# A change to a kernel

A Trainium2 kernel in Tile. Each change is traced through the code before it is run; then its result is given, and at the end why.

## The inputs

From the reference program:

~~~python
D_MODEL = 1024
BATCH = 1
SEQ = 256
DEPTH = 2
N_MIXERS = 4
N_MEM = 256
EPS = 1e-6
NEG = -1e30
D_FF = ((8 * D_MODEL // 3 + 255) // 256) * 256
POOL_WINDOWS = (2, 4, 8, 16)
POOL_GROUP = D_MODEL // len(POOL_WINDOWS)
NSA_HEADS = 16
NSA_KV_HEADS = 4
NSA_HEAD_DIM = D_MODEL // NSA_HEADS
NSA_CMP_BLOCK = 32
NSA_CMP_STRIDE = 16
NSA_SEL_BLOCK = 64
NSA_N_SELECT = 16
NSA_WINDOW = 512
NSA_CMP_HIDDEN = 4 * NSA_HEAD_DIM
NSA_Q_BLOCK = 64
NSA_KV_WIDTH = NSA_KV_HEADS * NSA_HEAD_DIM
NSA_FORCE = 1e4
NSA_IN_WIDTH = D_MODEL + 6 * NSA_KV_WIDTH + 3 * NSA_HEADS
GLA_HEADS = 4
GLA_DK = D_MODEL // 2 // GLA_HEADS
GLA_DV = D_MODEL // GLA_HEADS
GLA_GATE_RANK = 16
GLA_TAU = 16.0
GLA_CHUNK = 64
GLA_IN_WIDTH = 2 * GLA_HEADS * GLA_DK + 2 * GLA_HEADS * GLA_DV + GLA_GATE_RANK
CONV_WIDTH = 31
XATTN_HEADS = 4
XATTN_HEAD_DIM = D_MODEL // XATTN_HEADS
F32 = jnp.float32
DEPTH_2 = 1
HEAD_DIM = 64
DIFF_HEADS = 4
DIFF_V_DIM = 2 * HEAD_DIM
DSA_HEADS = 4
DSA_LATENT = 128
def setup_inputs(seed=0):
    out = dict(first_inputs(seed))
    for name, value in second_inputs(seed + 1).items():
        if name != "x":
            out[name + "_2"] = value
    return out
def setup_inputs(seed=0):
    import zlib
    import numpy as np
    out = dict(_drawn_inputs(seed))
    spreads = {}
    factors = {'ffn1_norm': 3.989,
     'mix_norm': 3.039,
     'xattn_norm': 8.0,
     'mem_norm': 8.0,
     'ffn2_norm': 5.268,
     'pool_b': 2.711,
     'norm_mix_2': 4.531,
     'gate_b_2': 8.0,
     'diff_lambda_2': 6.101,
     'diff_subln_2': 8.0,
     'dsa_kv_norm_2': 8.0,
     'norm_mlp_2': 3.582}
    for name, (base, spread) in spreads.items():
        noise = np.random.default_rng([zlib.crc32(name.encode()), seed]).standard_normal(out[name].shape)
        drawn = base * np.exp(spread * noise) if base else spread * noise
        out[name] = __import__('jax').numpy.asarray(drawn.astype(out[name].dtype))
    for name, factor in factors.items():
        out[name] = (out[name] * factor).astype(out[name].dtype)
    return out
~~~

## The kernel

This version passes the check below. Parts that the changes do not touch are left out, as marked.

~~~python
import math
from contextlib import ExitStack, contextmanager, nullcontext
import concourse.bass as bass
import concourse.tile as tile
from concourse import mybir
from concourse.masks import make_causal_mask, make_identity
F32 = mybir.dt.float32
F32R = mybir.dt.float32r
I32 = mybir.dt.int32
AF = mybir.ActivationFunctionType
ALU = mybir.AluOpType
AX = mybir.AxisListType
P = 128
S = 256
D = 1024
KT = D // P
F1 = 2816
F2 = 4096
EPS = 1e-6
NEG = -1e30
LAM_INIT = 0.8 - 0.6 * math.exp(-0.3 * 0)
class Slab:
    def __init__(self, n, parts):
        self.n, self.parts = n, parts
    def __call__(self, k, c=slice(None)):
        return [w[:, k % self.n, c] for w in self.parts[k // self.n]]
    def tile(self, k, m):
        return self(k, slice(m * P, (m + 1) * P))
class Net:
    def __init__(self, ctx, tc, a, out):
        self.tc, self.nc, self.a, self.out = tc, tc.nc, a, out
        pool = lambda name, bufs, **kw: ctx.enter_context(tc.tile_pool(name=name, bufs=bufs, **kw))
        self.cst = pool("cst", 1)
        self.wp = pool("wp", 3)
        self.ac = pool("ac", 1)
        self.tp = None
        self.pm = pool("pm", 4, space=bass.MemoryType.PSUM)
        self.dp = pool("dp", 1, space=bass.MemoryType.DRAM)
        self.pool = pool
        self.uid = 0
        self.fillers = []
    def name(self, s):
        self.uid += 1
        return f"{s}_{self.uid}"
    def tmp(self, shape, dtype=F32, tag="t", bufs=None, pool=None):
        kw = {} if bufs is None else {"bufs": bufs}
        return (pool or self.tp).tile(shape, dtype, tag=tag, name=self.name(tag), **kw)
    def psum(self, pool=None, tag="ps"):
        return (pool or self.pm).tile([P, 512], F32, tag=tag, name=self.name(tag))
    @contextmanager
    def phase(self, name, banks=0):
        was = self.tp
        with self.tc.tile_pool(name=self.name(name), bufs=2) as self.tp:
            if banks:
                with self.banks(banks) as pa:
                    yield pa
            else:
                yield None
        self.tp = was
    @contextmanager
    def banks(self, n):
        with self.tc.tile_pool(name=self.name("pa"), bufs=n, space=bass.MemoryType.PSUM) as pool:
            yield pool
    def fill(self, n=1):
        while n and self.fillers:
            try:
                next(self.fillers[0])
                n -= 1
            except StopIteration:
                self.fillers.pop(0)
    def hi(self, out, x, scale=None):
        if scale is None:
            return self.nc.scalar.copy(out, x)
        return self.nc.scalar.activation(out, x, AF.Copy, scale=scale)
    def lo(self, out, x, hi, scale=None):
        h = hi.bitcast(F32)
        if scale is None:
            return self.nc.vector.tensor_tensor(out, x, h, ALU.subtract)
        return self.nc.vector.scalar_tensor_tensor(out, x, scale, h, ALU.mult, ALU.subtract)
    @contextmanager
    def issue_after(self, *insts):
        with ExitStack() as ctx:
            for i in insts:
                ctx.enter_context(self.tc.issue_after(i.ins))
            yield
    def raw(self, src, shape):
        n = math.prod(shape)
        t = self.wp.tile([P, 2048], F32, tag="raw", name=self.name("raw"), bufs=4)[:, :n]
        pat = "p (a b) -> p a b"
        t = t.rearrange(pat, a=shape[0])
        if src is None:
            return t
        for p, k, ap in src if isinstance(src, list) else [(slice(None), slice(None), src)]:
            self.nc.sync.dma_start(t[p, k], ap)
        return t
    def slab(self, src, shape, perm=(None, None)):
        return self.split_slabs([self.raw(src, shape)], perm)[0]
    def split_slabs(self, raws, perm=(None, None), turn=1):
        rows = raws[0].shape[1]
        n = max(1, rows // 2)
        parts = [[self.halves(raw[:, i:i + n], *perm) for raw in raws] for i in range(0, rows, n)[::turn]]
        return [Slab(n, p) for p in zip(*parts[::turn])]
    def halves(self, raw, src=None, dst=None):
        a, b = raw.shape[1:]
        parts = []
        for t in ("wh", "wl"):
            w = self.wp.tile([P, 1024], F32R, tag=t, name=self.name(t), bufs=6)[:, :a * b]
            parts.append(w.rearrange("p (a b) -> p a b", a=a))
        wh, wl = parts
        if src is None:
            self.hi(wh, raw)
            self.lo(wl, raw, wh)
        else:
            for k in range(a):
                self.hi(dst(wh[:, k]), src(raw[:, k]))
                self.lo(dst(wl[:, k]), src(raw[:, k]), dst(wh[:, k]))
        return parts
    def mm3(self, out, w, x, start, stop, skip=True):
        mm = self.nc.tensor.matmul
        mm(out, w[0], x[0], start=start, stop=False, skip_group_check=skip)
        mm(out, w[0], x[1], start=False, stop=False, skip_group_check=skip)
        mm(out, w[1], x[0], start=False, stop=stop, skip_group_check=skip)
    def setup(self):
        nc, a, cst = self.nc, self.a, self.cst
        nat = self.wp.tile([P, 2, 2, 512], F32, tag="raw", name="x_rows", bufs=4)
# ... lines 126 to 129 left out
        self.ident = cst.tile([P, P], F32, name="ident")
        make_identity(nc, self.ident)
        self.ones = cst.tile([P, P], F32, name="ones")
        nc.vector.memset(self.ones, 1.0)
        nc.scalar.copy(cst.tile([P, 1], F32, name="first"), self.ones[:, :1])
        self.xT = cst.tile([P, KT, S], F32, name="xT")
        self.g = {}
        xs = self.pair(self.ac, KT, "xs")
        with self.phase("setup", 4) as px:
# ... lines 139 to 149 left out
            for h in range(2):
                for k in range(4 * h, 4 * h + 4):
                    g = self.g["ffn1_norm"][:, k:k + 1]
                    with self.issue_after(*last):
                        last = self.hi(xs[0][:, k], tiles[k], g), self.lo(xs[1][:, k], tiles[k], xs[0][:, k], g)
                with self.issue_after(*last):
                    parts.append([self.halves(raw[:, 4 * h:4 * h + 4]) for raw in raws])
            ws = [Slab(4, p) for p in zip(*parts)]
            for c, ps in enumerate(pss):
                k = c // 2 * 4 + c % 2
                nc.scalar.copy(self.xT[:, k:k + 3:2], ps.rearrange("p (t s) -> p t s", t=2))
        return xs, ws
    def first_slabs(self):
        win = self.a["ffn1_w_in"][0].rearrange("(k p) c -> p k c", p=P)
        raws = [self.raw(None, (KT, S)) for _ in range(2)]
        for v in (slice(0, 4), slice(4, KT)):
            for raw, f in zip(raws, (0, F1)):
                self.nc.sync.dma_start(raw[:, v], win[:, v, f:f + S])
        return raws
    def setup2(self):
        nc, a, cst = self.nc, self.a, self.cst
        v1 = ["mix_norm", "xattn_norm", "mem_norm", "ffn2_norm"]
        v2 = ["final_norm", "ada_b_2", "norm_mix_2", "norm_mlp_2", "norm_final_2", "diff_subln_2", "dsa_kv_norm_2", "c_2"]
# ... lines 173 to 175 left out
        yield
        for i, r in enumerate(rows):
            self.vector_columns(f"v{i + 1}", r)
        self.causal = cst.tile([P, S], F32, name="causal")
        nc.vector.memset(self.causal[:, :P], 0.0)
        make_causal_mask(nc, self.causal[:, P:], NEG)
        self.seen = cst.tile([P, 1], F32, name="seen")
        nc.gpsimd.affine_select(out=self.seen, in_=self.ones[:, :1], pattern=[[0, 1]], compare_op=ALU.is_ge,
                                fill=0.0, base=-31, channel_multiplier=1)
        self.cmask = cst.tile([P, 2, 15], F32, name="cmask")
        nc.vector.memset(self.cmask, 0.0)
        nc.gpsimd.affine_select(out=self.cmask, in_=self.cmask, pattern=[[P, 2], [-16, 15]],
                                compare_op=ALU.is_ge, fill=NEG, base=-31, channel_multiplier=1)
        self.bs = cst.tile([P, KT], F32, name="bs")
        nc.vector.tensor_tensor(self.bs, self.g["pool_b"], self.g["pool_scale"], ALU.mult)
        yield
    def load_rows(self, src, dst):
        nat = self.raw(src[0].rearrange("(r p) d -> p r d", p=P), (2, D))
        for k in range(KT):
            self.transpose2(dst[:, k], [nat[:, r, k * P:(k + 1) * P] for r in range(2)])
    def vector_rows(self, items, queue=None):
        rows = self.wp.tile([P, P], F32, tag="moda", name=self.name("vrows"), bufs=2)
        off = {}
        n = 0
        for key, ap in items:
            pat = "(r p) -> r p" if len(ap.shape) == 1 else "l (r p) -> (l r) p"
            flat = ap.rearrange(pat, p=P)
            m = flat.shape[0]
            (queue or self.nc.sync).dma_start(rows[n:n + m, :], flat)
            off[key] = (n, m)
            n += m
        return rows, off, n
    def vector_columns(self, nm, vr):
        rows, off, n = vr
        cols = self.cst.tile([P, n], F32, name=nm)
        ps = self.psum()
        self.nc.tensor.transpose(ps[:, :n], rows[:n, :], self.ident[:n, :n])
        self.nc.vector.tensor_copy(cols, ps[:, :n])
        for key, (o, m) in off.items():
            self.g[key] = cols[:, o:o + m]
    def transpose2(self, dst, srcs):
        ps = self.psum()
        n = len(srcs)
        for i, s in enumerate(srcs):
            self.nc.tensor.transpose(ps[:, i * P:(i + 1) * P], s, self.ident)
        self.nc.scalar.copy(dst, ps[:, :n * P])
    def pair(self, pool, n, tag, tags=None):
        tags = tags or (tag + "h", tag + "l")
        if tag == "xs" and pool is self.ac:
            return [self.wide(t, F32R)[:, :, :S] for t in tags]
        return [pool.tile([P, n, S], F32R, tag=t, name=self.name(t)) for t in tags]
    def wide(self, tag, dtype):
        return self.ac.tile([P, KT, S + 2], dtype, tag=tag, name=self.name(tag))
    def split(self, src, gain=None, tag="xs", pool=None, order=None):
        n = src.shape[1]
        xh, xl = self.pair(pool or self.ac, n, tag)
        for k in order or range(n):
            sc = None if gain is None else gain[:, k:k + 1]
            self.hi(xh[:, k], src[:, k], sc)
            self.lo(xl[:, k], src[:, k], xh[:, k], sc)
        return xh, xl
# ... lines 237 to 253 left out
    def squares(self, src, tags=None):
# ... lines 255 to 274 left out
    def row_rstd(self, sq, n, ps, eng=None):
        nc = self.nc
        for r in range(2):
            nc.tensor.matmul(ps[:, r:r + 1], sq[:, r * P:(r + 1) * P], self.ones[:, :1], start=True, stop=True)
        rn = self.tmp([P, 2], tag="rn")
        v = self.tmp([P, 2], tag="rv")
        eng = eng or nc.gpsimd
        nc.vector.tensor_scalar(v, ps[:, :2], 0.5 / n, 0.5 * EPS, ALU.mult, ALU.add)
        self.rsqrt(rn, v, eng)
        return rn
    def on_rows(self, out, rn):
        for r in range(2):
            self.nc.tensor.matmul(out[:, r * P:(r + 1) * P], rn[:, r:r + 1].broadcast_to([P, P]), self.ident,
                                  start=True, stop=True)
    def all_rstd(self, rn, ps):
        self.on_rows(ps[:, S:], rn)
        rb = self.tmp([P, S], tag="rb")
        self.nc.scalar.copy(rb, ps[:, S:])
        return rb
    def rstd(self, src, between=None):
        ps = self.psum()
        rn = self.row_rstd(self.squares(src), src.shape[1] * P, ps)
        if between:
            between()
        return self.all_rstd(rn, ps), rn
    def swiglu(self, w_in, w_out, gain, middle={}, after=0, first=None, cols=None):
        with self.phase("ffn", 4) as pa:
            return self._swiglu(pa, w_in, w_out, gain, middle, after, first, cols)
    def _swiglu(self, pa, w_in, w_out, gain, middle, after, first, cols):
# ... lines 304 to 310 left out
        def product(pss, ws, ks):
            for k in ks:
                for t, ps in enumerate(pss):
                    for hf in range(2):
                        self.mm3(ps[:, hf * S:(hf + 1) * S], ws[hf].tile(k, t), [x[:, k] for x in xs],
                                 start=(k == hf == 0), stop=(k == KT - 1))
        def evacuate(ps):
            gu = self.tmp([P, 2, S], tag="gu")
            nc.vector.tensor_tensor(gu, ps.rearrange("p (h s) -> p h s", h=2), rb2, ALU.mult)
            sg = self.tmp([P, S], tag="sg")
            nc.scalar.activation(sg, gu[:, 0], AF.Silu)
            h = self.tmp([P, S], tag="h")
            nc.vector.tensor_tensor(h, sg, gu[:, 1], ALU.mult)
            hh = self.tmp([P, S], F32R, tag="hh", bufs=6)
            hl = self.tmp([P, S], F32R, tag="hl", bufs=6)
            self.hi(hh, h)
            self.lo(hl, h, hh)
            return hh, hl
        def output(j, hs):
            wo = self.slab(wout[:, j * 2:j * 2 + 2, :], (2, D))
            last = j == nj - 1
            todo = [(t, m) for t in range(2) for m in range(KT)]
            if last:
                todo.sort(key=lambda z: z[1])
            for t, m in todo:
                self.mm3(acc[m // 2][:, (m % 2) * S:(m % 2 + 1) * S], wo.tile(t, m), hs[t],
                         start=(j == t == 0 and m % 2 == 0), stop=(last and t == 1))
                if last and t == 1 and cols:
                    tail(m)
# ... lines 340 to 369 left out
            def each(m):
                self.residual(acc, m, 0.5)
                put(m)
# ... lines 373 to 379 left out
    def residual(self, acc, m, scale=None):
        ps = acc[m // 2][:, (m % 2) * S:(m % 2 + 1) * S]
        x = self.xT[:, m]
        if scale is None:
            self.nc.vector.tensor_tensor(x, ps, x, ALU.add)
        else:
            self.nc.vector.scalar_tensor_tensor(x, ps, scale, x, ALU.mult, ALU.add)
    def sums(self, ps, cols, each, then=None):
        nc = self.nc
        n = cols.shape[2]
        pend = []
        def add():
            k, sq = pend.pop(0)
            for r in range(2):
                nc.tensor.matmul(ps[:, r * n:(r + 1) * n], sq[:, r * P:(r + 1) * P], cols[:, k],
                                 start=(k == r == 0), stop=(k == KT - 1), skip_group_check=True)
        def step(m):
            if m is None:
                while pend:
                    add()
                return
            each(m)
            sq = self.tmp([P, S], tag="sq1", bufs=4)
            nc.scalar.square(sq, self.xT[:, m])
            if then:
                then(m)
            pend.append((m, sq))
            if len(pend) > 2:
                add()
        return step
    def pool_mixer(self, gain, after=0):
        with self.phase("pool_mixer"):
            self._pool_mixer(gain, after)
    def _pool_mixer(self, gain, after):
        nc, a = self.nc, self.a
        rb, _ = self.rstd(self.xT, between=self.fill)
# ... lines 416 to 421 left out
        h = p = self.a1.tile([P, KT, S], F32, tag="qT", name="pool_h")
        split = {}
        w = self.slab(a["pool_w"][0].rearrange("g (k p) c -> p (g k) c", p=P), (KT, S))
        def product(g):
            ps = self.psum()
            for k in range(2):
                for m in range(2):
                    self.mm3(ps[:, m * S:(m + 1) * S], w.tile(2 * g + k, m), [z[:, k] for z in split[g]],
                             start=(k == m == 0), stop=(k == 1))
            for m in range(2):
                c = 2 * g + m
                y = self.tmp([P, S], tag="y")
                nc.scalar.activation(y, ps[:, m * S:(m + 1) * S], AF.Identity,
                                     bias=self.bs[:, c:c + 1], scale=self.g["pool_scale"][:, c:c + 1])
                nc.vector.tensor_tensor(self.xT[:, c], self.xT[:, c], y, ALU.add)
# ... lines 437 to 459 left out
    def memory(self):
        self.memT = self.a1.tile([P, KT, S], F32, tag="memT", name="memT")
        self.load_rows(self.a["mem"], self.memT)
        sq = self.squares(self.memT)
        yield
        ps = self.psum()
        rn = self.row_rstd(sq, D, ps)
        yield
        rb = self.all_rstd(rn, ps)
        for k in range(KT):
            self.nc.vector.tensor_tensor(self.memT[:, k], self.memT[:, k], rb, ALU.mult)
        yield
    def mem_kv(self, l):
# ... lines 473 to 477 left out
        self.kT = self.a1.tile([P, KT, S], F32, tag="kT", name=self.name("kT"))
        self.vN = self.a1.tile([P, 2, D], F32, tag="vN", name=self.name("vN"))
# ... lines 480 to 492 left out
    def col_tiles(self, ps, ws, xs, n=KT, c=0):
        for k in range(n):
            for m in range(2):
                self.mm3(ps[:, m * S:(m + 1) * S], ws.tile(k, c + m), [z[:, k] for z in xs],
                         start=(k == m == 0), stop=(k == n - 1))
    def row_tiles(self, ps, ws, xs):
        for k in range(KT):
            for r in range(2):
                self.mm3(ps[:, r * S:(r + 1) * S], [z[:, k, r * P:(r + 1) * P] for z in xs], ws(k),
                         start=(k == r == 0), stop=(k == KT - 1))
    def xattn(self, l):
        with self.phase("xattn", 4) as pa:
            self._xattn(pa, l)
    def _xattn(self, pa, l):
# ... lines 507 to 510 left out
        qh = self.a1.tile([P, KT, S], F32R, tag="qT", name=self.name("qT"))
# ... lines 512 to 516 left out
        def query_slabs(hs):
            return self.split_slabs([self.raw(wq[:, :, h * S:(h + 1) * S], (KT, S)) for h in hs],
                                    turn=-1 if order[0] else 1)
        def product(pss, wss, ks):
            for k in ks:
                for ws, ps in zip(wss, pss):
                    for m in range(2):
                        self.mm3(ps[:, m * S:(m + 1) * S], ws.tile(k, m), [x[:, k] for x in xs],
                                 start=(k == order[0] and m == 0), stop=(k == order[-1]))
        def two(tag):
            return [self.tmp([P, 2, S], F32R, tag=tag + z) for z in "hl"]
        def halves(dst, x):
            self.hi(dst[0], x)
            self.lo(dst[1], x, dst[0])
            return dst
        def put(h, ps):
            c = slice(2 * h, 2 * h + 2)
            halves((qh[:, c], ql[:, c]), ps.rearrange("p (t s) -> p t s", t=2))
        keys = []
        def key(h):
            keys.append(halves(two("k"), kT[:, 2 * h:2 * h + 2]))
        def head(h):
# ... lines 539 to 579 left out
            for t, m in todo:
                self.mm3(acc[m // 2][:, (m % 2) * S:(m % 2 + 1) * S], wo.tile(t, m), [o[:, t] for o in os],
                         start=(h == t == 0 and m % 2 == 0), stop=(h == 3 and t == 1))
        def between(n):
            if n == 0:
                product(pss[3:], last, order[2:])
                put(3, pss[3])
        for h in range(2):
            key(h)
        pss = [self.psum() for _ in range(4)]
# ... lines 590 to 607 left out
    def nsa(self, gain, after=0):
        with self.phase("nsa_t"):
            xs = self.split(self.xT, gain)
            sq = self.squares(self.xT)
            with self.tc.tile_pool(name="nsa", bufs=1) as ac:
                self._nsa(ac, xs, sq, after)
    def _nsa(self, ac, xs, sq, after):
        nc, a = self.nc, self.a
        w = a["nsa_w_in"][0].rearrange("(k p) c -> p k c", p=P)
        qT = self.a1.tile([P, KT, S], F32, tag="qT", name=self.name("qT"))
        kS = ac.tile([P, 2, 2, S], F32, tag="kS", name="kS")
        vS = ac.tile([P, 2, 2, S], F32, tag="vS", name="vS")
# ... lines 620 to 625 left out
        def queries(pq, kt):
            pss = [self.psum(pq) for _ in range(2)]
            for i in range(2):
                ws = self.slab(w[:, i * 4:(i + 1) * 4, kt * 512:(kt + 1) * 512], (4, 512), perm)
                for k in range(4):
                    for t in range(4):
                        self.mm3(pss[t // 2][:, (t % 2) * S:(t % 2 + 1) * S], ws.tile(k, t),
                                 [x[:, i * 4 + k] for x in xs], start=(i == k == 0 and t % 2 == 0),
                                 stop=(i == 1 and k == 3))
            return pss
        def put_queries(pss, kt):
            for i, ps in enumerate(pss):
                t = kt * 4 + i * 2
                nc.vector.tensor_tensor(qT[:, t:t + 2], ps.rearrange("p (t s) -> p t s", t=2), rb2, ALU.mult)
        def keys(i):
            c = D + 2 * S + i * 2 * S
            ws = self.slab(w[:, :, c:c + S], (KT, S))
            ps = self.psum()
            self.col_tiles(ps, ws, xs)
            nc.vector.tensor_tensor(kS[:, i], ps.rearrange("p (t s) -> p t s", t=2), rb2, ALU.mult)
        def values(i):
            c = D + 3 * S + i * 2 * S
            ws = self.slab(w[:, :, c:c + S], (KT, S))
            ps = self.psum()
            self.row_tiles(ps, ws, xs)
            for r in range(2):
                nc.scalar.activation(vS[:, i, r], ps[:, r * S:(r + 1) * S], AF.Copy, scale=rn[:, r:r + 1])
# ... lines 653 to 665 left out
        with self.banks(4) as pq, self.tc.tile_pool(name="nsa_cmp", bufs=1) as cp:
# ... lines 667 to 692 left out
        with self.tc.tile_pool(name="nsa_o", bufs=1) as op:
            self._nsa_out(op, after, qT, kS, vS, gate, pcT, vcB, soft)
    def _nsa_out(self, op, after, qT, kS, vS, gate, pcT, vcB, soft):
        nc, a = self.nc, self.a
        oh = self.a1.tile([P, KT, S], F32R, tag="memT", name="nsa_oh")
        ol = op.tile([P, KT, S], F32R, name="nsa_ol")
        with self.banks(2) as pa, self.tc.tile_pool(name="pb", bufs=2, space=bass.MemoryType.PSUM) as pb:
# ... lines 700 to 710 left out
    def nsa_compress(self, ac, w, xs, s, kcT, vcB):
        nc, a = self.nc, self.a
        ws = self.slab(w[:, :, D + s * S:D + (s + 1) * S], (KT, S))
        ps = self.psum()
        self.col_tiles(ps, ws, xs)
        yield
        c2 = ac.tile([P, 4, S], F32, tag="c2", name=self.name("c2"))
# ... lines 718 to 723 left out
        blk = ac.tile([P, 16, 4, 15], F32, tag="blk", name=self.name("blk"))
# ... lines 725 to 730 left out
        w1 = a["nsa_cmp_w1"][0, s].rearrange("(j p) c -> p j c", p=P)
        w1s = [self.raw(w1[:, i * 8:(i + 1) * 8, :], (8, S)) for i in range(2)]
        w2 = ac.tile([P, 2, 2, 64], F32, tag="w2", name=self.name("w2"))
        for i in range(2):
            nc.sync.dma_start(w2[:, :, i, :], a["nsa_cmp_w2"][0, s].rearrange("(k p) c -> p k c", p=P))
        ps = self.psum()
# ... lines 737 to 740 left out
        hid = ac.tile([P, 2, 4, 32], F32, tag="hid", name=self.name("hid"))
# ... lines 742 to 745 left out
        ps = self.psum()
# ... lines 747 to 762 left out
    def pipeline(units, between, turn=1):
        active = []
        for n, u in enumerate(list(units) + [None] * 8):
            if u is not None:
                active.append(u)
            elif not active:
                break
            active = [x for x in active[::turn] if next(x, x) is not x][::turn]
            between(n)
# ... lines 772 to 822 left out
        def between(n):
            next(soft, None)
            if n % 2 == 0:
                self.fill()
# ... lines 827 to 829 left out
    def nsa_compressed(self, qT, kcT, gate, pcT):
        nc = self.nc
        pqs = []
        for qt in range(2):
# ... lines 834 to 852 left out
            nc.vector.memset(pq, 0.0)
            smv = sm.rearrange("p (g r) -> p r g", g=4)[:, :, :, None].broadcast_to([P, 4, 4, 15])
            nc.vector.tensor_tensor(pq[:, :, :, :15], pc.rearrange("p (g r) n -> p r g n", g=4), smv, ALU.mult)
            pqs.append(pq)
            yield
        for qt in range(2):
# ... lines 859 to 863 left out
    def modulation(self):
        nc, a = self.nc, self.a
        cs = self.cst.tile([P, KT], F32, name="cs")
        nc.scalar.activation(cs, self.g["c_2"], AF.Silu)
        self.mod = self.cst.tile([P, 6, KT], F32, name="mod")
        mod = self.mod.rearrange("p a k -> p (a k)")
        w = a["ada_w_2"][0].rearrange("(k p) c -> p k c", p=P)
        part = self.cst.tile([P, 48, 4], F32, name="modp")
        for i in range(24):
            raw = self.raw(w[:, :, i * S:(i + 1) * S], (KT, S))
            acc = self.tmp([P, S], tag="moda")
            nc.vector.tensor_scalar_mul(acc, raw[:, 0], cs[:, 0:1])
            for k in range(1, KT):
                nc.vector.scalar_tensor_tensor(acc, raw[:, k], cs[:, k:k + 1], acc, ALU.mult, ALU.add)
            turned = self.tmp([P, 2, 4, 32], tag="modt")
            nc.vector.transpose(out=turned.rearrange("p t q j -> p (t q j)"), in_=acc)
            nc.vector.tensor_reduce(part[:, 2 * i:2 * i + 2], turned, AX.X, ALU.add)
            yield
        four = self.tmp([P, 32], tag="four", bufs=1)
        nc.vector.tensor_tensor(four, self.ident[:, :32], self.ident[:, 32:64], ALU.add)
        for q in (2, 3):
            nc.vector.tensor_tensor(four, four, self.ident[:, q * 32:(q + 1) * 32], ALU.add)
        ps = self.psum()
        for q in range(4):
            nc.tensor.matmul(ps[q * 32:(q + 1) * 32, :48], four, part[:, :, q], start=True, stop=True)
        nc.vector.tensor_tensor(mod, ps[:, :48], self.g["ada_b_2"], ALU.add)
        self.gain = self.cst.tile([P, 2, KT], F32, name="gain")
        for i, (n, c) in enumerate((("norm_mix_2", 1), ("norm_mlp_2", 4))):
            nc.vector.scalar_tensor_tensor(self.gain[:, i], self.mod[:, c], 1.0, self.g[n], ALU.add, ALU.mult)
        yield
    def lam(self):
        with self.phase("lam"):
            self._lam()
    def _lam(self):
        nc, a = self.nc, self.a
        dl = self.tmp([P, 4, 64], tag="dl", bufs=1)
        nc.scalar.dma_start(dl.rearrange("p a d -> p (a d)"),
                            a["diff_lambda_2"][0].rearrange("(o a) d -> o (a d)", o=1).broadcast_to([P, 256]))
        pr = self.tmp([P, 2, 64], tag="dlp", bufs=1)
        nc.vector.tensor_tensor(pr, dl[:, 0::2], dl[:, 1::2], ALU.mult)
        e = self.tmp([P, 2], tag="dle", bufs=1)
        nc.vector.tensor_reduce(e, pr, AX.X, ALU.add)
        nc.scalar.activation(e, e, AF.Exp)
        self.nlam = self.cst.tile([P, 1], F32, name="nlam")
        nc.vector.tensor_tensor(self.nlam, e[:, 1:2], e[:, 0:1], ALU.subtract)
        nc.vector.tensor_scalar_add(self.nlam, self.nlam, -LAM_INIT)
    def rel_bias(self):
        nc, a = self.nc, self.a
        rb = self.tmp([33, 12], tag="relb", bufs=1)
        nc.vector.memset(rb, NEG)
        nc.sync.dma_start(rb[:32], a["rel_bias_2"])
        for c in (0, 8):
            nc.vector.tensor_scalar_mul(rb[:, c:c + 4], rb[:, c:c + 4], 8.0)
        oh = self.tmp([33, 384], tag="oneh", bufs=1)
        nc.sync.dma_start(oh, a["onehot"])
        yield
        ps = self.psum()
        nc.tensor.matmul(ps[:12, :384], rb, oh, start=True, stop=True)
        row = self.tmp([12, 384], tag="brow", bufs=1)
        nc.vector.tensor_copy(row, ps[:12, :384])
        dram = self.dp.tile([12, 384], F32, name="bias_rows")
        nc.sync.dma_start(dram, row)
        self.bias = self.ab.tile([P, 12, S], F32, name="bias")
        yield
        for i in range(4):
            t = self.tmp([P, 3, S], tag="brev", bufs=1)
            src = bass.AP(tensor=dram.tensor, offset=dram.offset + i * 3 * 384, ap=[[1, P], [384, 3], [1, S]])
            nc.sync.dma_start(t, src)
            yield
            rev = bass.AP(tensor=t.tensor, offset=t.offset + S - 1, ap=[list(t.ap[0]), [S, 3], [-1, S]])
            nc.vector.tensor_copy(self.bias[:, i * 3:(i + 1) * 3], rev)
    def ahead(self, i, gain):
        xg = [self.wide("xs" + t, F32R) for t in "hl"]
        sh = self.mod[:, 3 * i, :, None].broadcast_to([P, KT, 2])
        self.hi(xg[0][:, :, S:], sh)
        self.lo(xg[1][:, :, S:], sh, xg[0][:, :, S:])
        def put(k):
            g = gain[:, k:k + 1]
            self.hi(xg[0][:, k, :S], self.xT[:, k], g)
            self.lo(xg[1][:, k, :S], self.xT[:, k], xg[0][:, k, :S], g)
        return xg, put
    def behind(self, pss, rb, n=P):
        nc = self.nc
        b = self.tmp([P, len(pss)], tag="shift")
        res = []
        for i, ps in enumerate(pss):
            nc.vector.tensor_copy(b[:n, i:i + 1], ps[:n, S:S + 1])
            t = self.tmp([P, S], tag="bhd", bufs=4)
            nc.vector.tensor_tensor(t[:n], ps[:n, :S], rb[:n], ALU.mult)
            res.append((t[:n], b[:n, i:i + 1]))
        return res
    def mix_columns(self):
        nc = self.nc
        fg = self.g["final_norm"]
        self.both = self.cst.tile([P, KT, 2], F32, name="both")
        nc.vector.memset(self.both, 1.0)
        nc.vector.tensor_tensor(self.both[:, :, 1], fg, fg, ALU.mult)
        self.fgg = self.cst.tile([P, KT], F32, name="fgg")
        nc.vector.tensor_tensor(self.fgg, fg, self.gain[:, 0], ALU.mult)
        return self.both
    def final_and_mix(self, ps, between):
        nc = self.nc
        v = self.tmp([P, 4], tag="fv")
        pv = ps[:, :4].rearrange("p (r j) -> p j r", r=2)
        nc.vector.tensor_scalar(v[:, :2], pv[:, 0], 0.5 / D, 0.5 * EPS, ALU.mult, ALU.add)
        nc.vector.tensor_scalar_mul(v[:, 2:], pv[:, 1], 0.5 / D)
        nc.vector.scalar_tensor_tensor(v[:, 2:], v[:, :2], EPS, v[:, 2:], ALU.mult, ALU.add)
        rn = self.tmp([P, 4], tag="frn")
        self.rsqrt(rn, v, nc.vector)
        between()
        rb = self.psum()
        self.on_rows(rb[:, :S], rn[:, 2:])
        self.on_rows(rb[:, S:], rn[:, :2])
        self.frb = self.a2.tile([P, 2, S], F32, name="frb")
        nc.scalar.copy(self.frb, rb.rearrange("p (j s) -> p j s", j=2))
        return self.frb[:, 0]
    def final_x(self):
        fg = self.g["final_norm"]
        for k in range(KT):
            self.nc.vector.scalar_tensor_tensor(self.xT[:, k], self.xT[:, k], fg[:, k:k + 1], self.frb[:, 1], ALU.mult, ALU.mult)
    def modulated(self, xs, i, rb, gain):
        nc = self.nc
        for k in range(KT):
            t = self.tmp([P, S], tag="un", bufs=3)
            nc.vector.scalar_tensor_tensor(t, self.xT[:, k], gain[:, k:k + 1], rb, ALU.mult, ALU.mult)
            sh = self.mod[:, 3 * i, k:k + 1]
            nc.scalar.activation(xs[0][:, k], t, AF.Identity, bias=sh)
            nc.vector.scalar_tensor_tensor(xs[1][:, k], t, sh, xs[0][:, k].bitcast(F32), ALU.add, ALU.subtract)
    def second_mixer(self, *sums):
        with self.tc.tile_pool(name="a2", bufs=1) as self.a2:
            gates, oA, oB, oC = self.second_attention(*sums)
            with self.phase("merge", 4) as pa:
                return self.merge(pa, gates, oA, oB, oC)
    def second_attention(self, sums, xg, tail):
        nc, a, a2 = self.nc, self.a, self.a2
        xs = self.pair(a2, KT, "xs2")
        w = a["w_in_2"][0].rearrange("(k p) c -> p k c", p=P)
        def proj(c0, dst, scale=1.0):
            ws = self.slab(w[:, :, c0:c0 + S], (KT, S))
            ps = self.psum()
            self.col_tiles(ps, ws, xs)
            nc.scalar.mul(dst, ps.rearrange("p (t s) -> p t s", t=2), scale)
        def nat(c0, dst):
            ws = self.slab(w[:, :, c0:c0 + S], (KT, S))
            ps = self.psum()
            self.row_tiles(ps, ws, xs)
            nc.scalar.copy(dst, ps.rearrange("p (r s) -> p r s", r=2))
        def gate(i):
            ws = self.slab(w[:, :, 3240 + i * S:3240 + (i + 1) * S], (KT, S))
            ps = self.psum()
            self.col_tiles(ps, ws, xs)
            for m in range(2):
                t = 2 * i + m
                nc.scalar.activation(gates[t // KT][:, t % KT], ps[:, m * S:(m + 1) * S], AF.Sigmoid,
                                     bias=self.g["gate_b_2"][:, t:t + 1])
        aq = a2.tile([P, 4, S], F32, tag="aq", name="aq")
        ak = a2.tile([P, 4, S], F32, tag="ak", name="ak")
        av = a2.tile([P, 2, 512], F32, tag="av", name="av")
        bq = a2.tile([P, 4, S], F32, name="bq")
        iq = a2.tile([P, 2, S], F32, tag="iq", name="iq")
        ik = a2.tile([P, S], F32, name="ik")
        cq = a2.tile([P, 2, S], F32, tag="cq", name="cq")
        ck = a2.tile([P, 2, S], F32, tag="ck", name="ck")
        cv = a2.tile([P, 2, S], F32, name="cv")
        kvT = a2.tile([P, S], F32, name="kvT")
        kvN = a2.tile([P, 2, P], F32, name="kvN")
        iw = a2.tile([P, 2, 8], F32, name="iw")
        notsel = []
        with self.phase("index", 4) as pi:
            side = [self.latent_index(pi, w, sums, xg, tail, xs, iq, ik, iw, kvT, kvN), self.dsa_select(pi, iq, ik, iw, notsel)]
            next(side[0])
            work = [lambda i=i: proj(i * S, aq[:, 2 * i:2 * i + 2]) for i in range(2)]
            work += [lambda i=i: proj(512 + i * S, ak[:, 2 * i:2 * i + 2]) for i in range(2)]
            work += [lambda i=i: nat(1024 + i * S, av[:, :, i * S:(i + 1) * S]) for i in range(2)]
            for f in work:
                f()
# ... lines 1040 to 1047 left out
        gates = [self.wide("xs" + t, F32)[:, :, :S] for t in "hl"] + [a2.tile([P, KT, S], F32, name="gates")]
        work = [lambda i=i: proj(1536 + i * S, bq[:, 2 * i:2 * i + 2], 128 ** -0.5) for i in range(2)]
        work += [lambda: proj(2472, cq), lambda: proj(2728, ck), lambda: nat(2984, cv)]
        work += [lambda i=i: gate(i) for i in range(12)]
        n = len(work)
        done = 0
        def fill(tick):
            nonlocal done
            while work and done < (tick + 1) * 1.35:
                work.pop(0)()
                done += 1
        with self.phase("att", 3) as pa, self.banks(1) as pb:
            out = {}
            dif = self.diff(pa, pb, aq, ak, av, out)
# ... lines 1062 to 1065 left out
            work.pop(0)()
        return gates, out["a"], out["b"], out["c"]
    def latent_index(self, pi, w, sums, xg, tail, xs, iq, ik, iw, kvT, kvN):
        nc = self.nc
        raw0 = self.raw(w[:, :, 2048:2048 + S], (KT, S))
        raw1 = self.raw(w[:, :, 2304:2472], (KT, 168))
        wi = [self.tmp([P, KT, 8], F32R, tag="wi" + t, bufs=1) for t in "hl"]
        self.hi(wi[0], raw1[:, :, 160:168])
        self.lo(wi[1], raw1[:, :, 160:168], wi[0])
        parts = [[], []]
        for i in (0, 4):
            parts[0].append(self.halves(raw0[:, i:i + 4]))
            parts[1].append([self.wp.tile([P, 1024], F32R, tag=t, name=self.name(t), bufs=6)
                             .rearrange("p (a b) -> p a b", a=4) for t in ("wh", "wl")])
            four = lambda t: t[:, :, P:].rearrange("p k (r c) -> p k r c", r=4)
            for dst, src in ((lambda t: t[:, :, :P], raw1[:, i:i + 4, :P]),
                             (four, raw1[:, i:i + 4, None, 128:160].broadcast_to([P, 4, 4, 32]))):
                hi, lo = [dst(t) for t in parts[1][-1]]
                self.hi(hi, src)
                self.lo(lo, src, hi)
        ws = [Slab(4, p) for p in parts]
        pss = [self.psum(pi, "pi") for _ in range(4)]
        psw = self.psum()
        W = S + 2
        def product(ks):
            for k in ks:
                x = [z[:, k] for z in xg]
                for i, ps in enumerate(pss):
                    self.mm3(ps[:, :W], ws[i // 2].tile(k, i % 2), x, start=(k == 0), stop=(k == KT - 1))
                self.mm3(psw[:8, :W], [z[:, k] for z in wi], x, start=(k == 0), stop=(k == KT - 1))
        product([0])
        tail(None)
        rb = self.final_and_mix(sums, lambda: product([1, 2]))
        product(range(3, KT))
        self.modulated(xs, 0, rb, self.fgg)
        (z, b), *rest = self.behind(pss, rb)
        kr = self.tmp([P, S], tag="kr", bufs=1)
        nc.vector.tensor_scalar(kr, z, b, None, ALU.add)
        sq = self.tmp([P, S], tag="sqs", bufs=1)
        nc.scalar.activation(sq, z, AF.Square, bias=b)
        for dst, (z, b) in zip((iq[:, 0], iq[:, 1], ik), rest):
            nc.scalar.activation(dst, z, AF.Identity, bias=b)
        iwT = self.tmp([8, S], tag="iwT", bufs=1)
        z, b = self.behind([psw], rb, 8)[0]
        nc.vector.tensor_scalar(iwT, z, b, None, ALU.add)
        yield
        ps = self.psum(pi, "pi")
        for r in range(2):
            nc.tensor.transpose(ps[:, 256 + r * 8:256 + (r + 1) * 8], iwT[:, r * P:(r + 1) * P], self.ident[:8, :8])
        nc.vector.tensor_copy(iw, ps[:, 256:272].rearrange("p (r c) -> p r c", r=2))
        rn = self.row_rstd(sq, P, ps)
# ... lines 1117 to 1121 left out
        ps = self.psum()
# ... lines 1123 to 1125 left out
    def merge(self, pa, gates, oA, oB, oC):
        nc, a = self.nc, self.a
        srcs = [a[n][0].rearrange("(k p) c -> p k c", p=P) for n in ("w_br_a_2", "w_br_b_2", "w_br_c_2")]
        wo = a["w_o_2"][0].rearrange("(k p) c -> p k c", p=P)
        rows = (slice(0, 4), slice(4, 6), slice(6, KT))
        acc = [self.psum(pa) for _ in range(4)]
        def branches(c):
            cs = slice(c * S, (c + 1) * S)
            ws = self.slab([(slice(None), v, z[:, :, cs]) for v, z in zip(rows, srcs)], (KT, S))
            t = self.tmp([P, 3, 2, S], tag="mrg")
            for j, (v, o) in enumerate(zip(rows, (oA, oB, oC))):
                ps = self.psum()
                ks = range(v.start, v.stop)
                for k in ks:
                    for m in range(2):
                        self.mm3(ps[:, m * S:(m + 1) * S], ws.tile(k, m), [z[:, k - v.start] for z in o],
# ... lines 1142 to 1144 left out
                if j:
                    nc.vector.tensor_tensor(t[:, 0], t[:, 0], t[:, j], ALU.add)
            ms = [self.tmp([P, 2, S], F32R, tag="ms" + z) for z in "hl"]
            self.hi(ms[0], t[:, 0])
            self.lo(ms[1], t[:, 0], ms[0])
            return ms
        def output(c, ms):
            ws = self.slab(wo[:, 2 * c:2 * c + 2, :], (2, D))
            todo = [(t, m) for t in range(2) for m in range(KT)]
            if c == 3:
                todo.sort(key=lambda z: z[1])
            for t, m in todo:
                self.mm3(acc[m // 2][:, (m % 2) * S:(m % 2 + 1) * S], ws.tile(t, m), [z[:, t] for z in ms],
                         start=(c == t == 0 and m % 2 == 0), stop=(c == 3 and t == 1))
                if c == 3 and t == 1:
                    tail(m)
# ... lines 1161 to 1166 left out
        ps = self.psum()
        xg, put = self.ahead(1, self.gain[:, 1])
        def each(m):
            self.residual(acc, m, self.mod[:, 2, m:m + 1])
            put(m)
# ... lines 1172 to 1174 left out
    def biased_softmax(self, ps, bias, scale, norm=True):
# ... lines 1176 to 1191 left out
    def causal_transpose(self, pb, p):
        nc = self.nc
        ps = self.psum(pb, "tr")
        for j in range(3):
            nc.tensor.transpose(ps[:, j * P:(j + 1) * P], p[:, j * P:(j + 1) * P], self.ident)
        pT = self.tmp([P, 384], tag="pT3", bufs=4)
        nc.scalar.copy(pT, ps[:, :384])
        return pT
    def diff(self, pa, pb, aq, ak, av, out):
# ... lines 1201 to 1226 left out
        def norm():
            oN = self.a2.tile([P, 2, 512], F32, tag="aq", name="dif_o")
# ... lines 1229 to 1256 left out
    def dsa_select(self, pi, iq, ik, iw, out):
        nc = self.nc
        for qt in range(2):
            n = (qt + 1) * P
            sc = self.a2.tile([P, n], F32, name=f"isc{qt}")
# ... lines 1262 to 1276 left out
            wk = self.a2.tile([P, n], F32, name=f"iwk{qt}")
# ... lines 1278 to 1349 left out
    def mlp(self, *sums):
        with self.phase("mlp", 4) as pa:
            self._mlp(pa, *sums)
    def _mlp(self, pa, sums, xg, tail):
        nc, a = self.nc, self.a
        w1 = a["w_ff1_2"][0].rearrange("(k p) c -> p k c", p=P)
        w2 = a["w_ff2_2"][0].rearrange("(k p) c -> p k c", p=P)
        nh = F2 // S
        def evacuate(ps, rb=None):
# ... lines 1359 to 1370 left out
        def output(j, hs):
            wo = self.slab(w2[:, 2 * j:2 * j + 2, :], (2, D))
            last = j == nh - 1
            todo = [(t, m) for t in range(2) for m in range(KT)]
            if last:
                todo.sort(key=lambda z: z[1])
            for t, m in todo:
                self.mm3(acc[m // 2][:, (m % 2) * S:(m % 2 + 1) * S], wo.tile(t, m), [z[:, t] for z in hs],
                         start=(j == t == 0 and m % 2 == 0), stop=(last and t == 1))
                if last and t == 1:
                    tail(m)
        wss = self.split_slabs([self.raw(w1[:, :, i * S:(i + 1) * S], (KT, S)) for i in range(2)])
        pss = [[self.psum(p) for _ in range(2)] for p in (None, pa)]
        def product(ks):
            for k in ks:
                for ws, ps in zip(wss, pss):
                    for m in range(2):
                        self.mm3(ps[m][:, :S + 2], ws.tile(k, m), [x[:, k] for x in xg], start=(k == 0),
                                 stop=(k == KT - 1))
# ... lines 1390 to 1393 left out
        rb = self.all_rstd(rn, sums)
# ... lines 1395 to 1407 left out
        ps = self.psum()
# ... lines 1409 to 1416 left out
    def xs_tile(self, xs):
        return self.tmp([P, KT, S], tag="fy", bufs=1)
    def mlp_rows(self, ps):
        nc = self.nc
        v = self.tmp([P, 2], tag="rv")
        nc.vector.tensor_scalar(v, ps[:, :2], 0.5 / D, 0.5 * EPS, ALU.mult, ALU.add)
        rn = self.tmp([P, 2], tag="rn")
        self.rsqrt(rn, v, nc.vector)
        return rn
    def finish(self, acc, ps, y):
# ... lines 1427 to 1431 left out
        pss = {}
# ... lines 1433 to 1437 left out
        for c in range(2):
            for r in range(2):
# ... lines 1440 to 1442 left out
                else:
                    nc.scalar.mul(o, pss[c, r], rn[:, r:r + 1])
                (nc.scalar if r else nc.sync).dma_start(self.out[0, r * P:(r + 1) * P, c * 512:(c + 1) * 512], o)
    def run(self):
        a = self.a
        ffn = lambda l, n, **kw: self.swiglu(a[n + "_w_in"][l], a[n + "_w_out"][l],
                                             self.g[n + "_norm"][:, l * KT:(l + 1) * KT], **kw)
        mix = lambda l: self.g["mix_norm"][:, l * KT:(l + 1) * KT]
        mod = self.modulation()
        middle = {j: (lambda: next(mod)) for j in range(3, 12)}
        with self.tc.tile_pool(name="a1", bufs=1) as self.a1:
            first = self.setup()
            self.fillers += [self.setup2(), self.mem_kv(0)]
            ffn(0, "ffn1", middle={j: self.fill for j in range(2, 7)}, after=2, first=first)
            self.pool_mixer(mix(0), after=1)
            self.xattn(0)
            ffn(0, "ffn2", middle=middle, after=2)
            ffn(1, "ffn1", middle=middle, after=1)
            self.nsa(mix(1), after=1)
            self.xattn(1)
        with self.tc.tile_pool(name="ab", bufs=1) as self.ab:
            bias = self.rel_bias()
            def step():
                next(mod, None)
                next(bias, None)
            ps = ffn(1, "ffn2", middle={2: self.lam, **{j: step for j in middle}}, cols=self.mix_columns)
            sums = self.second_mixer(*ps)
        self.mlp(*sums)
_INS = [
    "x", "mem", "ffn1_norm", "ffn1_w_in", "ffn1_w_out", "mix_norm", "xattn_norm", "mem_norm", "xattn_w_q",
    "xattn_w_kv", "xattn_w_o", "ffn2_norm", "ffn2_w_in", "ffn2_w_out", "pool_w", "pool_b", "pool_scale",
    "nsa_w_in", "nsa_cmp_pos", "nsa_cmp_w1", "nsa_cmp_w2", "nsa_w_o", "final_norm", "c_2", "rel_bias_2",
    "ada_w_2", "ada_b_2", "norm_mix_2", "w_in_2", "gate_b_2", "diff_lambda_2", "diff_subln_2",
    "dsa_kv_norm_2", "dsa_w_uv_2", "w_br_a_2", "w_br_b_2", "w_br_c_2", "w_o_2", "norm_mlp_2", "w_ff1_2",
    "w_ff2_2", "norm_final_2",
]
def _bucket_rows():
    import numpy as np
    j = np.arange(384) - 127
    n = np.maximum(j, 0)
    nf = np.maximum(n, 1).astype(np.float32)
    large = 16 + (np.log(nf / np.float32(16)) / np.float32(math.log(8)) * np.float32(16)).astype(np.int32)
    b = np.where(j < 0, 32, np.where(n < 16, n, np.minimum(large, 31)))
    rows = np.zeros((33, 384), np.float32)
    rows[b, np.arange(384)] = 1
    return rows
def kernel(**inputs):
# ... lines 1490 to 1496 left out
    for n, v in given.items():
        arrays[f"in_{n}_dram"] = v
        aps[n] = nc.dram_tensor(f"in_{n}_dram", v.shape, mybir.dt.from_np(v.dtype), kind="ExternalInput").ap()
    out = nc.dram_tensor("out_0_dram", (1, S, D), F32, kind="ExternalOutput").ap()
    with tile.TileContext(nc) as tc, ExitStack() as ctx:
        Net(ctx, tc, aps, out).run()
    r = run_bass_kernel_spmd(nc, [arrays], core_ids=[0])
    return r.results[0]["out_0_dram"]
~~~

## The check

Each version is built for the chip and then run in the instruction-level simulator with its race detector on. The run must end, and the outputs must be finite and agree with the reference within bounds. A version can fail by a data race, a semaphore race, a deadlock, NaN or inf, wrong values, a read of memory that it has not written, or a refusal by the build. The simulator fills memory that was never written with NaN and refuses most reads of bytes that still belong to an earlier tile. Tile gives a tile its slot at its first write; tiles of one tag take their slots in the order in which the code first writes them, while other ready work may be reordered; a deadlock over slots is found when the kernel is built.

## Change 1, to the kernel above

~~~diff
--- before.py
+++ after.py
@@ -188,7 +188,21 @@
                                 compare_op=ALU.is_ge, fill=NEG, base=-31, channel_multiplier=1)
         self.bs = cst.tile([P, KT], F32, name="bs")
         nc.vector.tensor_tensor(self.bs, self.g["pool_b"], self.g["pool_scale"], ALU.mult)
+        src = a["diff_lambda_2"][0].rearrange("(a two) d -> two a d", two=2)
+        dl = []
+        for i in range(2):
+            t = self.wp.tile([P, P], F32, tag="moda", name=self.name("dl"), bufs=2)
+            dl.append(t.rearrange("p (a d) -> p a d", a=2))
+            nc.sync.dma_start(dl[i], src[i:i + 1].broadcast_to([P, 2, 64]))
         yield
+        pr = self.tmp([P, 2, 64], tag="dlp", bufs=1)
+        nc.vector.tensor_tensor(pr, dl[0], dl[1], ALU.mult)
+        e = self.tmp([P, 2], tag="dle", bufs=1)
+        nc.vector.tensor_reduce(e, pr, AX.X, ALU.add)
+        nc.scalar.activation(e, e, AF.Exp)
+        self.nlam = self.cst.tile([P, 1], F32, name="nlam")
+        nc.vector.tensor_tensor(self.nlam, e[:, 1:2], e[:, 0:1], ALU.subtract)
+        nc.vector.tensor_scalar_add(self.nlam, self.nlam, -LAM_INIT)
     def load_rows(self, src, dst):
         nat = self.raw(src[0].rearrange("(r p) d -> p r d", p=P), (2, D))
         for k in range(KT):
@@ -891,22 +905,6 @@
         for i, (n, c) in enumerate((("norm_mix_2", 1), ("norm_mlp_2", 4))):
             nc.vector.scalar_tensor_tensor(self.gain[:, i], self.mod[:, c], 1.0, self.g[n], ALU.add, ALU.mult)
         yield
-    def lam(self):
-        with self.phase("lam"):
-            self._lam()
-    def _lam(self):
-        nc, a = self.nc, self.a
-        dl = self.tmp([P, 4, 64], tag="dl", bufs=1)
-        nc.scalar.dma_start(dl.rearrange("p a d -> p (a d)"),
-                            a["diff_lambda_2"][0].rearrange("(o a) d -> o (a d)", o=1).broadcast_to([P, 256]))
-        pr = self.tmp([P, 2, 64], tag="dlp", bufs=1)
-        nc.vector.tensor_tensor(pr, dl[:, 0::2], dl[:, 1::2], ALU.mult)
-        e = self.tmp([P, 2], tag="dle", bufs=1)
-        nc.vector.tensor_reduce(e, pr, AX.X, ALU.add)
-        nc.scalar.activation(e, e, AF.Exp)
-        self.nlam = self.cst.tile([P, 1], F32, name="nlam")
-        nc.vector.tensor_tensor(self.nlam, e[:, 1:2], e[:, 0:1], ALU.subtract)
-        nc.vector.tensor_scalar_add(self.nlam, self.nlam, -LAM_INIT)
     def rel_bias(self):
         nc, a = self.nc, self.a
         rb = self.tmp([33, 12], tag="relb", bufs=1)
@@ -1069,45 +1067,33 @@
         nc = self.nc
         raw0 = self.raw(w[:, :, 2048:2048 + S], (KT, S))
         raw1 = self.raw(w[:, :, 2304:2472], (KT, 168))
-        wi = [self.tmp([P, KT, 8], F32R, tag="wi" + t, bufs=1) for t in "hl"]
-        self.hi(wi[0], raw1[:, :, 160:168])
-        self.lo(wi[1], raw1[:, :, 160:168], wi[0])
-        parts = [[], []]
-        for i in (0, 4):
-            parts[0].append(self.halves(raw0[:, i:i + 4]))
-            parts[1].append([self.wp.tile([P, 1024], F32R, tag=t, name=self.name(t), bufs=6)
-                             .rearrange("p (a b) -> p a b", a=4) for t in ("wh", "wl")])
-            four = lambda t: t[:, :, P:].rearrange("p k (r c) -> p k r c", r=4)
-            for dst, src in ((lambda t: t[:, :, :P], raw1[:, i:i + 4, :P]),
-                             (four, raw1[:, i:i + 4, None, 128:160].broadcast_to([P, 4, 4, 32]))):
-                hi, lo = [dst(t) for t in parts[1][-1]]
-                self.hi(hi, src)
-                self.lo(lo, src, hi)
+        parts = [[self.halves(raw[:, i:i + 4]) for i in (0, 4)] for raw in (raw0, raw1)]
         ws = [Slab(4, p) for p in parts]
         pss = [self.psum(pi, "pi") for _ in range(4)]
-        psw = self.psum()
+        tiles = [(ws[0], 0, P), (ws[0], P, P), (ws[1], 0, P), (ws[1], P, 40)]
         W = S + 2
         def product(ks):
             for k in ks:
                 x = [z[:, k] for z in xg]
-                for i, ps in enumerate(pss):
-                    self.mm3(ps[:, :W], ws[i // 2].tile(k, i % 2), x, start=(k == 0), stop=(k == KT - 1))
-                self.mm3(psw[:8, :W], [z[:, k] for z in wi], x, start=(k == 0), stop=(k == KT - 1))
+                for ps, (w1, c, m) in zip(pss, tiles):
+                    self.mm3(ps[:m, :W], w1(k, slice(c, c + m)), x, start=(k == 0), stop=(k == KT - 1))
         product([0])
         tail(None)
         rb = self.final_and_mix(sums, lambda: product([1, 2]))
         product(range(3, KT))
         self.modulated(xs, 0, rb, self.fgg)
-        (z, b), *rest = self.behind(pss, rb)
+        (z, b), *rest = self.behind(pss[:3], rb)
         kr = self.tmp([P, S], tag="kr", bufs=1)
         nc.vector.tensor_scalar(kr, z, b, None, ALU.add)
         sq = self.tmp([P, S], tag="sqs", bufs=1)
         nc.scalar.activation(sq, z, AF.Square, bias=b)
-        for dst, (z, b) in zip((iq[:, 0], iq[:, 1], ik), rest):
+        for dst, (z, b) in zip((iq[:, 0], iq[:, 1]), rest):
             nc.scalar.activation(dst, z, AF.Identity, bias=b)
+        z, b = self.behind(pss[3:], rb, 40)[0]
         iwT = self.tmp([8, S], tag="iwT", bufs=1)
-        z, b = self.behind([psw], rb, 8)[0]
-        nc.vector.tensor_scalar(iwT, z, b, None, ALU.add)
+        nc.vector.tensor_scalar(iwT, z[32:40], b[32:40], None, ALU.add)
+        for i in range(0, P, 32):
+            nc.vector.tensor_scalar(ik[i:i + 32], z[:32], b[:32], None, ALU.add)
         yield
         ps = self.psum(pi, "pi")
         for r in range(2):
@@ -1465,7 +1451,7 @@
             def step():
                 next(mod, None)
                 next(bias, None)
-            ps = ffn(1, "ffn2", middle={2: self.lam, **{j: step for j in middle}}, cols=self.mix_columns)
+            ps = ffn(1, "ffn2", middle={j: step for j in middle}, cols=self.mix_columns)
             sums = self.second_mixer(*ps)
         self.mlp(*sums)
 _INS = [
~~~

### Trace

1. The diff, hunk by hunk.
 - `setup2`: two `[P, P]` tiles of `wp` tag `moda` (bufs 2) are filled by broadcast DMAs. After the second `yield` come `pr`, `e` and `nlam` (tags `dlp`, `dle` in `self.tp`, and `cst`).
 - `lam`/`_lam`: removed, along with the `dl` tile and the scalar-queue DMA.
 - `latent_index`, weights: `wi` and the four-fold replicated weight tiles go. Four `halves` calls make the parts, and `psw` goes.
 - `latent_index`, product: `tiles` gives widths 128, 128, 128, 40.
 - `latent_index`, evacuation: `behind` runs on three banks, then on one with n = 40. `iwT` is read from rows 32:40, and `ik` is written in four 32-row pieces.
 - `run`: key 2 leaves the `middle` dict.

2. Which lambda rows arrive? The removed load `"(o a) d -> o (a d)"` into `[P, 4, 64]` gave four rows of 64, multiplied as `dl[:, 0::2]` by `dl[:, 1::2]`: 0·1 and 2·3. The new `"(a two) d -> two a d"` maps row 2a+two, so `src[0:1]` holds rows 0 and 2, and `src[1:2]` holds rows 1 and 3. Each is `[1, 2, 64]`, and `broadcast_to([P, 2, 64])` repeats only the source, which a DMA may do. The destination `t.rearrange("p (a d) -> p a d", a=2)` covers all 128 columns once. The product `pr[:, 0]` = 0·1 and `pr[:, 1]` = 2·3, as before. The reduction, `Exp`, subtraction and `-LAM_INIT` are textually the same.

3. Are the `moda` slots free? `vector_rows` takes the same tag, shape and bufs 2. The lines that build `rows` in `setup2` are left out, but `for i, r in enumerate(rows): self.vector_columns(...)` reads each row tile through a transpose before the new tiles are written. Those transposes wait only on row DMAs issued earlier on their queue. `dl[0]` and `dl[1]` can therefore take the two slots as the transposes finish. Both stay live until `pr`, and no third `moda` tile of `wp` is written between. No slot cycle follows. `self.tmp(..., tag="moda")` in `modulation` belongs to `self.tp`, a different pool.

4. When does the tail after the second `yield` run, and is `self.tp` valid then? The fillers are `[setup2(), mem_kv(0)]`, with `self.fill` at j = 2..6 of the first ffn.
 - Call at j = 2: up to the first yield.
 - Call at j = 3: the columns, masks, `bs` and both DMAs, then the second yield.
 - Call at j = 4: the lambda tail runs, StopIteration pops the generator, and with n still 1 `mem_kv` makes its first step, as it did before.

 All three fall inside `with self.phase("ffn", 4)`, so `self.tp` is the ffn pool. `pr` and `e` are written and consumed before control returns, so closing that pool strands nothing. The growth there is about half a KiB.

5. Is `nlam` written before its reader? The reader is presumably in the left-out body of `diff`, which runs in `second_attention`. `nlam` lives in `cst`, open for the whole kernel, and its last write is now in the first ffn. Inside `setup2`, `a`, `nc` and `self.cst` are bound. Removing key 2 leaves keys 3..11, the form that `ffn(0, "ffn2", middle=middle, ...)` already passes.

6. Engine chain of the tail: DVE multiply, DVE reduce, ACT `Exp` in place, DVE subtract reading `e` and writing `nlam`, DVE add on `nlam`. Same-engine steps need waits too; the Trainium skill's Vector engine page warns that the drain does not make a read-after-write safe. Every operand here is a pool tile whose accesses Tile tracks, and nothing sits in a critical section, so Tile emits the waits. The waits removed with `_lam` guarded only its own tiles.

7. `halves` of `raw1`: `raw1[:, 0:4]` is `[P, 4, 168]`. The tile `[P, 1024]` is cut to 672 columns and viewed as 4 × 168, and `hi`/`lo` fill every column. `Slab(4, p)` with `w1(k, slice(c, c + m))` gives part k//4, row k%4: for k = 0 part 0 row 0, for k = 3 part 0 row 3, for k = 7 part 1 row 3. The last slice is 128:168, inside 168. There are four `wh` and four `wl` tiles against 6 bufs, the same number as before. The new order (raw0 both halves, then raw1) needs four slots before `product([0])`, as the earlier order did, and earlier holders are released by matmuls already issued.

8. Which columns land where? Bank 0 holds 2048..2175, bank 1 holds 2176..2303, bank 2 holds 2304..2431, and bank 3 holds 2432..2471. In bank 3, rows 0..31 are the former `128:160` source of `ik`, and rows 32..39 are the former `160:168` source of `wi`. The old `ik` bank held those 32 columns repeated four times, because the broadcast over r precedes c.

9. Does the 40-row matmul break an accumulation? Output `ps[:40, :258]` uses 1032 bytes of one 2 KiB bank. Each of the four `pi` tiles has its own bank and one group, with `start` at k = 0 and `stop` at k = 7. The Trainium skill's PSUM page says start clears the written quadrants; here 0 and 1, with no other group in that bank. Rows 40..63 are never read: `behind(pss[3:], rb, 40)` reads `ps[:n]` with n = 40. Dropping `psw` releases demand on `pm`.

10. Slots in `behind`: the first call writes `b` `[P, 3]` and three `bhd` tiles; the second writes `b` `[P, 1]` and one `bhd`. `shift` has the default two bufs and `bhd` has four, so nothing must be evicted while it is live. In the first call `(z, b), *rest` leaves two pairs, zipped with `iq[:, 0]` and `iq[:, 1]`. `kr` and `sq` use bank 0's pair before `z, b` is rebound.

11. Is `iwT <- z[32:40], b[32:40]` legal? Tensor and pointer scalar both start at partition 32, the same quadrant, and the output starts at 0. It has one tensor input, so the two-tensor-input quadrant hang of the Vector page has no first party here. That page's hold model compares input quadrants with earlier inputs and output with earlier outputs, thus treating a different output quadrant as ordinary. Rows 32..39 of `t` and `b` were written by `t[:40]` and `b[:40]`.

12. `ik` pieces: i = 0, 32, 64, 96 write `ik[i:i + 32]` from `z[:32] + b[:32]`. The four outputs are disjoint, start on quadrant boundaries and cover 128 rows by 256 columns. At i = 96 the last row is 127. Input and scalar start at 0 each time. The result equals the old `Identity` with bias, replica by replica, so `dsa_select` finds every row of `ik` written. The transposes read `iwT` on 8 rows with `self.ident[:8, :8]`, unchanged.

13. Left-out lines of `latent_index` after `row_rstd` could name a removed local. `wi`, `psw` and `four` served only the weights and the evacuation replaced here, and no printed line names them afterwards. Space in the index phase shrinks.

14. Weighing: no step found a fault. The riskiest access is the quadrant-shifting DVE write in `nc.vector.tensor_scalar(ik[i:i + 32], z[:32], b[:32], None, ALU.add)`. It closes because `range(0, P, 32)` gives aligned starts while both inputs share a start partition. The next is the reuse of `moda`, closed by the `vector_columns` reads before it. The forecast is a pass, with the remaining doubt on a builder rule for partition shifts and on left-out lines.

Verdict before the run: it passes the check (chance of passing: 88 in 100).

### Result

The version passed the check. It also gave the right result on a Trainium2 chip.

## Why change 1 passed

A near version read memory that it had not written, or went out of bounds:

~~~text
RuntimeError: Attempt to read data for sbuf tensor vN_355_2513 (id: 326) accessed memory that's uninitialized
~~~

From that version to this one:

~~~diff
--- before.py
+++ after.py
@@ -189,5 +189,4 @@
         self.bs = cst.tile([P, KT], F32, name="bs")
         nc.vector.tensor_tensor(self.bs, self.g["pool_b"], self.g["pool_scale"], ALU.mult)
-        yield
         src = a["diff_lambda_2"][0].rearrange("(a two) d -> two a d", two=2)
         dl = []
~~~

The change could most easily have broken in the pacing of the fillers. With its default `n=1`, `fill` advances `self.fillers[0]` by one `yield` per call, and `mem_kv(0)` stands behind `setup2()`, so each `yield` in `setup2` uses up one call. The old `setup2` had two, the last at its end, and the third call met StopIteration, popped it and, with `n` still 1, took the first step of `mem_kv`.

This version keeps two: the lambda loads stand before the second `yield`, and the arithmetic after it runs to the generator's end. The third call runs that tail, pops `setup2` and still starts `mem_kv`.

The near version differs only by one more `yield`, before `src = a["diff_lambda_2"]...`. There the third call stops at the last `yield`, and `mem_kv` starts one call later. The message names `vN`, the tile `mem_kv` allocates: a reader of it came before the write of what it reads. The reader is likely in `xattn`. Its lines, the writes of `vN` and the rest of `mem_kv` are left out, so the layer is not shown. The rule comes from the code of `fill`; the message confirms what it protects. The shifted writes of `ik` and `iwT` passed too.

The trace in hindsight. Step 4 decided it: "with n still 1 `mem_kv` makes its first step, as it did before" is the count that holds. It was raised to check `self.tp`, and step 14 ranked the shifted `ik` write and `moda` as the risks, without saying that a late `mem_kv` leaves part of `vN` unwritten. The clause of step 3 that the transposes "wait only on row DMAs" is too narrow: in `vector_columns` they also read `self.ident` and need a PSUM tile. Step 4 rests on the left-out bodies of `setup` and `_swiglu` for which call falls at which j, step 3 on the left-out row loads, step 5 on an unseen reader of `nlam`, and step 13 on unseen lines of `latent_index`. The result settles step 14's doubt on partition shifts: the build accepted them, and the separate chip run gave the right result.

To carry over. When work is added to a generator that `fill` drains one `yield` per call, count its yields before and after, and check that the generators queued behind it still finish before their tiles are read.
